# A change to a kernel

A Trainium2 kernel in raw Bass. Each change is traced through the code before it is run; then its result is given, and at the end why.

## The inputs

From the reference program:

~~~python
D_MODEL = 2048
BATCH = 1
SEQ = 256
DEPTH = 1
PLE_DIM = 256
ATTN_HEADS = 16
ATTN_KV_HEADS = 4
ATTN_HEAD_DIM = 64
ATTN_GROUP = ATTN_HEADS // ATTN_KV_HEADS
ATTN_Q_WIDTH = ATTN_HEADS * ATTN_HEAD_DIM
ATTN_KV_WIDTH = ATTN_KV_HEADS * ATTN_HEAD_DIM
WINDOW = 128
ATTN_BLOCK = 128
ROPE_THETA = 10000.0
HGRN_WIDTH = D_MODEL // 2
HGRN_EXPAND = 128
HGRN_HEADS = HGRN_WIDTH // HGRN_EXPAND
HGRN_DK = HGRN_EXPAND
HGRN_DV = HGRN_WIDTH // HGRN_HEADS
HGRN_CHUNK = 64
D_FF = ((8 * D_MODEL + 3 * 256 - 1) // (3 * 256)) * 256
RMS_EPS = 1e-6
IN_SIZES = (ATTN_Q_WIDTH, ATTN_KV_WIDTH, ATTN_KV_WIDTH,
            HGRN_HEADS * HGRN_DK, HGRN_HEADS * HGRN_DK, HGRN_HEADS * HGRN_DV, HGRN_HEADS * HGRN_DV,
            D_MODEL, D_MODEL)
IN_WIDTH = sum(IN_SIZES)
HEAD_DIM = 128
N_HEADS_A = 8
N_HEADS_B = 8
MIX_WIDTH = (N_HEADS_A + N_HEADS_B) * HEAD_DIM
KV_RANK = 256
IDX_HEADS = 16
IDX_DIM = 64
TOPK_MAX = 256
N_BUCKETS = 32
MAX_DISTANCE = 128
D_FF_2 = 5632
EPS = 1e-6
def setup_inputs(seed=0):
    out = dict(first_inputs(seed))
    for name, value in second_inputs(seed + 1).items():
        if name != "x":
            out[name + "_2"] = value
    return out
def setup_inputs(seed=0):
    import zlib
    import numpy as np
    out = dict(_drawn_inputs(seed))
    spreads = {}
    factors = {'hgrn_gnorm': 3.204,
     'g_mix_post': 3.331,
     'g_ffn_pre': 3.302,
     'g_ffn_post': 4.448,
     'g_ple_pre': 8.0,
     'g_ple_post': 4.571,
     'kv_norm_g_2': 8.0,
     'fgate_b_2': 64.0,
     'norm1_g_2': 5.098,
     'norm2_g_2': 8.0,
     'conv_b_2': 7.944,
     'final_g_2': 7.93}
    for name, (base, spread) in spreads.items():
        noise = np.random.default_rng([zlib.crc32(name.encode()), seed]).standard_normal(out[name].shape)
        drawn = base * np.exp(spread * noise) if base else spread * noise
        out[name] = __import__('jax').numpy.asarray(drawn.astype(out[name].dtype))
    for name, factor in factors.items():
        out[name] = (out[name] * factor).astype(out[name].dtype)
    return out
~~~

## The kernel

This version passes the check below. Parts that the changes do not touch are left out, as marked.

~~~python
from contextlib import ExitStack
import numpy as np
import concourse.bass as bass
from concourse import mybir
F32 = mybir.dt.float32
F32R = mybir.dt.float32r
U8 = mybir.dt.uint8
I32 = mybir.dt.int32
ALU = mybir.AluOpType
ACT = mybir.ActivationFunctionType
AX = mybir.AxisListType
P = 128
T = 256
D = 2048
NC = D // P
DFF = 5632
NF = DFF // P
UT = 8
UW = UT * P
RAW = 4
SPL = 3
LOOK = 2
NU = 8
PARTS = [(0, 15), (15, 30), (30, 44)]
EPS = 1e-6
# ... lines 26 to 29 left out
LEVELS = [64, 32, 16, 8, 4, 2, 1]
# ... lines 31 to 33 left out
    at, out = 0, {}
# ... lines 35 to 60 left out
def block2_columns():
# ... lines 62 to 69 left out
    m[64:80] = range(BIW, BIW + 16)
    m[96:104] = range(FB, FB + 8)
# ... lines 72 to 110 stand in the diff
        for i in range(8):
            mix2 += [("w_in_2", (name, i), c) for c in range(NC)]
# ... lines 113 to 123 left out
class Queue:
    def __init__(self, sem):
        self.sem, self.items, self.count, self.seen = sem, [], 0, {}
    def waits(self, waits):
# ... lines 128 to 139 left out
        walk(list(waits))
        return list(need.values())
    def __call__(self, fn, *waits, mark=True):
        need = self.waits(waits)
        if mark:
            self.count += 1
        self.items.append((need, fn, (self.sem, 1) if mark else None))
        return (self.sem, self.count) if mark else None
    def dma(self, fn, sem, *waits):
        self.items.append((self.waits(waits), fn, (sem, 16)))
# ... lines 150 to 158 left out
        self.ap, self.free, self.held = ap, [], False
# ... lines 160 to 162 left out
    def next(self):
        self.n += 1
        return self.slots[(self.n - 1) % len(self.slots)]
# ... lines 166 to 168 left out
        for _ in self.slots:
# ... lines 170 to 175 left out
        s.held, s.free = False, free
class Later:
    r = None
def program(nc, d, out):
    ctx = ExitStack()
    with ctx:
# ... lines 182 to 185 left out
        pe, act, dve, pool, sp = (Queue(sem(n)) for n in ("s_pe", "s_act", "s_dve", "s_pool", "s_sp"))
        raw = sb("raw", [P, RAW, UW])
        hi = sb("hi", [P, SPL, UW], F32R)
        lo = sb("lo", [P, SPL, UW], F32R)
        X = sb("X", [P, NC, T])
        XS = sb("XS", [P, NC, 2 * T], F32R)
        HS = sb("HS", [P, 16, 2 * T], F32R)
        prm = sb("prm", [P, NPRM])
        cst = sb("cst", [P, NCST])
        lvl = sb("lvl", [P, len(LEVELS) + 1, P], U8)
# ... lines 196 to 200 left out
        small = sb("small", [P, 96])
        ARENA = 14848
        arena = sb("arena", [P, ARENA])
        banks = [ctx.enter_context(nc.psum_tensor(f"bank{i}", [P, 512], F32)) for i in range(8)]
        W = Ring([b[:, :] for b in banks[0:3]])
        S = [Slot(b[:, :]) for b in banks[3:8]]
# ... lines 207 to 214 left out
        def col(name, i=0, rows=slice(0, P)):
            a = PCOL[name][0] + i
            return prm[rows, a:a + 1]
        def const(name, a=0, b=None, rows=slice(0, P)):
            lo_, hi_ = CCOL[name]
            return cst[rows, lo_ + a:(hi_ if b is None else lo_ + b)]
        ident = const("ident")
        ones = const("ones", 0, P)
        def load(queue, name, dst, src, *waits):
            s = sem(name)
            queue.dma(lambda e: e.dma_start(dst, src), s, *waits)
            return (s, 16)
        def tt(o, a, b, op):
            return lambda e: e.tensor_tensor(o, a, b, op)
        def stt(o, a, s, b, op0, op1):
            return lambda e: e.scalar_tensor_tensor(out=o, in0=a, scalar=s, in1=b, op0=op0, op1=op1)
        def ts(o, a, s1, s2, op0, op1=None):
            if op1 is None:
                return lambda e: e.tensor_scalar(o, a, s1, None, op0)
            return lambda e: e.tensor_scalar(o, a, s1, s2, op0, op1)
        def cp(o, a):
            return lambda e: e.tensor_copy(o, a)
        def acp(o, a):
            return lambda e: e.copy(o, a)
        def fn_(o, a, f, scale=1.0, bias=None, accum=None):
            def go(e):
                kw = {}
                if bias is not None:
                    kw["bias"] = bias
                if accum is not None:
                    kw["accum_out"] = accum
                return e.activation(o, a, f, scale=scale, **kw)
            return go
        def mm(o, l, r, start, stop):
            return lambda e: e.matmul(o, l, r, start=start, stop=stop, skip_group_check=True)
# ... lines 250 to 252 left out
        unit_src, tile_unit = [], []
        for name, n in phases:
            base = len(unit_src)
            unit_src += [(name, i) for i in range(units_of(n))]
# ... lines 257 to 269 stand in the diff
        def step():
            for g in list(tasks):
                if next(g, "end") == "end":
                    tasks.remove(g)
            for g in list(sides):
                if next(g, "end") == "end":
                    sides.remove(g)
        def settle(cond):
            n = 0
            while not cond():
                step()
                n += 1
                assert n < 500, "nothing moves"
        def finish():
# ... lines 284 to 315 stand in the diff
            s = TMP.take()
            t = act(acp(s.ap, bank.ap[:, T:2 * T]), tok, s.free)
# ... lines 318 to 329 left out
        def evict_u(bank, tok, r=None):
# ... lines 331 to 373 left out
        def rms(squares, n, bank):
            r = RT.next()
            p = bank.ap[:, 0:T]
            s, t = squares.end
# ... lines 378 to 386 stand in the diff
                while squares.left:
                    yield
                holder.r = rms(squares, n, bank)
                yield
            return go()
        def table(tok_list, tensor, base=0):
            def rhs(i):
# ... lines 394 to 412 stand in the diff
        hg_area = [region(0, HB), region(HB, HB)]
        a_arg = [region(o_ + 1024 * i, 1024) for i in range(2)]
        a_qk = [region(o_ + 1024 * (2 + i), 1024) for i in range(2)]
        a_st = region(o_ + 4096, 1024)
# ... lines 417 to 420 left out
        a_ka = [region(at0 + 2048 + 256 * i, 256) for i in range(2)]
        a_vt = region(at0 + 2560, 512).rearrange("p (t n) -> p t n", t=2)
        a_cos = region(at0 + 3072, 256)
        a_sin = region(at0 + 3328, 256)
        a_s = [region(at0 + 3584 + 768 * i, 768).rearrange("p (h n) -> p h n", h=2) for i in range(2)]
        a_pt = [region(at0 + 5120 + 768 * i, 768).rearrange("p (h n) -> p h n", h=2) for i in range(2)]
# ... lines 427 to 439 stand in the diff
        c2 = float(np.array([np.float32(TWO_PI - c1).view(np.uint32) & np.uint32(0xFFFFF000)], np.uint32).view(np.float32)[0])
        c3 = float(np.float32(TWO_PI - c1 - c2))
        def turn(dst, shift, t):
# ... lines 443 to 446 left out
            t = dve(stt(rr, nn, -c2, rr, ALU.mult, ALU.add), t)
            t = dve(stt(rr, nn, -c3, rr, ALU.mult, ALU.add), t)
            t = dve(ts(rr, rr, float(TWO_PI * shift), 3.1415925, ALU.add, ALU.min), t)
# ... lines 450 to 461 stand in the diff
        lbt = {}
        def bounds_side():
# ... lines 464 to 467 left out
            tb = dve(tt(e1, lb1, mx, ALU.subtract), t)
            ta = act(fn_(e0, e0, ACT.Exp), ta)
            tb = act(fn_(e1, e1, ACT.Exp), tb)
# ... lines 471 to 474 left out
            lbt["t"] = dve(ts(oml, lbs, -1.0, 1.0, ALU.mult, ALU.add), t)
        sides.append(bounds_side())
# ... lines 477 to 483 stand in the diff
            for _ in range(4):
                yield
            t = pe(mm(S[4].ap[0:8, :], t5c, oh, True, True), t_oh, S[4].free)
# ... lines 487 to 491 left out
        kv = {}
        def ev_rope(key, outs, i):
# ... lines 494 to 527 left out
        def ev_turned(dst, r, free, done):
            def go(bank, tok):
                u, t = yield from evict_u(bank, tok, r)
                yield
                yield from turned(u, t, dst, S[4], free, done)
            return go
        def softmax(s_ap, H, tok, sc_, sink=None):
# ... lines 535 to 545 left out
            for h in range(H):
                for i in range(2):
                    part = s_ap[:, h, P * i:P * i + P * (i + 1)]
# ... lines 549 to 555 left out
            t6 = dve(lambda e: e.reciprocal(sm, sm), t5)
            for i in range(2):
                w = P * (i + 1)
                part = s_ap[:, :, P * i:P * i + w]
                t7 = dve(tt(part, part, sm[:, i * H:i * H + H].unsqueeze(2).to_broadcast([P, H, w]), ALU.mult), t6)
            yield
            return t7
        def turn_probs(s_ap, pt_ap, bks, tok, free):
            for h, b in enumerate(bks):
                for i, c in enumerate((0, P, 2 * P)):
                    t = pe(tr(b.ap[:, i * P:(i + 1) * P], s_ap[:, h, c:c + P], ident), tok, b.free)
            yield
            for h, b in enumerate(bks):
                t2 = act(acp(pt_ap[:, h, :], b.ap[:, 0:3 * P]), t, free)
                b.free = [t2]
            yield
            return t, t2
        ya_tok, yh_tok = [None] * 8, [None] * 8
        att = {"left": 2}
        att_done = []
# ... lines 576 to 581 stand in the diff
                while not all(k in kv for k in (("q", 2 * gp), ("q", 2 * gp + 1), "k", ("v", 0), ("v", 1))):
                    yield
                for i, b in enumerate(bks):
                    g = 2 * gp + i
                    for (q0, kn, o) in ((0, P, 0), (P, 2 * P, P)):
                        for half in range(2):
                            t = pe(mm(b.ap[:, o:o + kn], a_qa[g][half][rows, q0:q0 + P], a_ka[half][rows, 0:kn],
                                      half == 0, half == 1), kv["q", g], kv["k"], b.free)
# ... lines 590 to 610 left out
        htok, hdone, h_on = {}, {}, {}
        def ev_hf(h):
            f, i = h // 4, h % 4
            def go(bank, tok):
                u, t = yield from evict_u(bank, tok, pre)
# ... lines 616 to 622 stand in the diff
                tb = act(fn_(k, u.ap, ACT.Sigmoid, scale=-1.0), t)
                U.give(u, [tb])
# ... lines 625 to 629 left out
        def ev_hq(h):
            f, i = h // 4, h % 4
            def go(bank, tok):
# ... lines 633 to 637 left out
                ta = act(fn_(s.ap, u.ap, ACT.Sigmoid), t, s.free)
                yield
                while f and att["left"]:
# ... lines 641 to 654 stand in the diff
        stages = [128] + LEVELS + [0]
        def hgrn_side(f):
            A = hh[f]
# ... lines 658 to 662 left out
            prior = [att_done, hdone.get(0)]
# ... lines 664 to 670 left out
            for i, h in enumerate(heads):
# ... lines 672 to 674 left out
                tb = dve(lambda e, w=w: e.tensor_tensor_scan(a_bf[:, w], const("ones"), a_arg[1][:, w], 0.0,
# ... lines 676 to 678 left out
            toks = [htok[h, x] for h in heads for x in ("q", "k", "v")]
            at = [{} for _ in stages]
            qk_free = [prior, prior]
            arg_free = [prior, [tb]]
            def differences(n):
                m = stages[n]
                if m:
# ... lines 686 to 692 stand in the diff
                    g = a_arg[n % 2].rearrange("p (n w) -> p n w", w=2 * m)
                    act(fn_(g[:, :, m:2 * m], g[:, :, m:2 * m], ACT.Exp), at[n]["d"])
                    at[n]["e"] = act(fn_(g[:, :, 0:m], g[:, :, 0:m], ACT.Exp, scale=-1.0), at[n]["d"])
# ... lines 696 to 704 left out
            def sums(n):
                m = stages[n]
                qk = a_qk[n % 2]
                left, right, tk = (qk, qk, at[n]["p"]) if m else (A["k"], A["q"], toks)
                pair = S[0:2] if n % 2 else S[2:4]
                if m == 128:
# ... lines 711 to 716 stand in the diff
                            x = (4 * k + i) * P
                            t = pe(mm(b.ap[:, i * P:(i + 1) * P], left[:, x:x + P], right[:, x:x + P], True, True),
                                   tk, b.free)
                at[n]["s"] = t
                qk_free[n % 2] = [t]
            def places(n):
                m = stages[n]
                pair = S[0:2] if n % 2 else S[2:4]
                t = at[n]["s"]
                if m == 128:
# ... lines 727 to 740 stand in the diff
                for k, fstep in enumerate(steps):
# ... lines 742 to 747 stand in the diff
            sqs = []
            for k in range(2):
                b = S[k]
# ... lines 751 to 760 left out
            for k, (tk, b) in enumerate(sqs):
                oq = A["q"][:, 512 * k:512 * k + 512]
                sqb = a_arg[0][:, 512 * k:512 * k + 512]
# ... lines 764 to 767 left out
            for k, (t5_, sqb, oq) in enumerate(sqs):
                b = S[2 + k]
                sqs[k] = (pe(mm(b.ap, ones, sqb, True, True), t5_, b.free), sqb, oq)
# ... lines 771 to 782 stand in the diff
                yield
            hdone[f] = [t, hdone["pv"]]
        def ev_hg(h):
            def go(bank, tok):
                u, t = yield from evict_u(bank, tok, pre)
                yield
                while not U.has():
# ... lines 790 to 803 left out
        ga_tok = [None] * NC
        def ev_ga(n):
            def go(bank, tok):
                t = yield from evict_to(bank, tok, X[:, n, :], x_free, pre)
# ... lines 808 to 819 stand in the diff
            for i in range(2):
                group(xrhs, NC, ev_rope(("q", g), a_qa[g], i))
        for f in range(2):
            for ev in (ev_hf, ev_hq, ev_hi):
# ... lines 824 to 834 stand in the diff
            def go(bank, tok):
                u, t = yield from evict_u(bank, tok, pre)
                yield
                gbs[n] = (act(fn_(u.ap, u.ap, ACT.Sigmoid), t), u)
            return go
# ... lines 840 to 846 stand in the diff
        mx_tok = [None] * NC
        def ev_wb(n):
            def go(bank, tok):
                u, t = yield from evict_u(bank, tok)
                while n not in gbs:
                    yield
# ... lines 853 to 864 stand in the diff
            while m_tok[n] is None:
                yield
            mx_tok[n] = yield from split_to(XS[:, n, :], X[:, n, :], None, m_tok[n], last_gb)
# ... lines 868 to 872 left out
        ER = region(NC * T + 2 * T, NC * T).rearrange("p (c t) -> p c t", c=NC)
        er_tok = [None] * NC
        arena1 = [att_done, hdone[0], hdone[1], yh_tok[7]]
# ... lines 876 to 889 stand in the diff
            def go(bank, tok):
                t = yield from evict_to(bank, tok, Y[:, n, :], free)
                t2 = squares.add(Y[:, n, :], t)
                yield
                y_tok[n] = dve(ts(Y[:, n, :], Y[:, n, :], col(gname, n), None, ALU.mult), t2)
            return go
        def add_post(squares, gnext, xs_free, x_tok, filler):
            finish_tasks()
# ... lines 898 to 903 stand in the diff
                t = dve(tt(Y[:, c, :], Y[:, c, :], r.ap, ALU.mult), r.tok, y_tok[c])
                t = pool(tt(X[:, c, :], X[:, c, :], Y[:, c, :], ALU.add), t, x_tok)
                h, l = XS[:, c, 0:T], XS[:, c, T:2 * T]
# ... lines 907 to 914 stand in the diff
                for c in range(NC):
                    nxt.add(X[:, c, :], toks[c])
                    if c % 4 == 3:
                        yield
            tasks.append(squares_later())
            return nxt, toks
        def add_low(toks, c, xs_free):
            t, t2, h, l, g = toks[c]
            toks[c] = dve(stt(l, X[:, c, :], g, h.bitcast(F32), ALU.mult, ALU.subtract), t2, xs_free)
        def no_filler(i):
            pass
        post = Squares()
        p_tok = []
        t_x = None
        for n in range(NC):
            last = group(table(mx_tok, XS), NC, ev_post(n, "g_mix_post", post, arena1))
            if n == 0:
# ... lines 932 to 940 stand in the diff
            hs_tok = [None] * 16
            last_up = [None]
            def pair(i, free):
                slot = i % 16
                eg, eu = mid(i, slot, free, hs_tok)
# ... lines 946 to 954 stand in the diff
                    made += 1
                def rhs_h(i, a=a):
# ... lines 957 to 963 stand in the diff
            while not U.has():
# ... lines 965 to 994 left out
            def go(bank, tok):
                if pi == 0:
                    y_tok[n] = yield from evict_to(bank, tok, Y[:, n, :], y_tok[n])
                    return
                u, t = yield from evict_u(bank, tok)
                t = dve(tt(Y[:, n, :], Y[:, n, :], u.ap, ALU.add), t, y_tok[n])
                U.give(u, [t])
                if pi == 2:
                    t = post1.add(Y[:, n, :], t)
                    yield
                    t = dve(ts(Y[:, n, :], Y[:, n, :], col("g_ffn_post", n), None, ALU.mult), t)
                y_tok[n] = t
            return go
        last_up, hs_free = ffn(nxt, xs_tok, pre1, mid1, down1, last_wb)
# ... lines 1009 to 1022 stand in the diff
                u, t = yield from evict_u(bank, tok, pre2)
                yield
                t = act(fn_(u.ap, u.ap, ACT.Sigmoid), t)
                yield
                while er_tok[n] is None:
                    yield
                t = dve(tt(Y[:, n, :], u.ap, ER[:, n, :], ALU.mult), t, er_tok[n], free)
                U.give(u, [t])
                t = post2.add(Y[:, n, :], t)
                yield
                y_tok[n] = dve(ts(Y[:, n, :], Y[:, n, :], col("g_ple_post", n), None, ALU.mult), t)
# ... lines 1034 to 1043 stand in the diff
        b_bk = b_iq
        b_bq = region(2048, 2048).rearrange("p (c t) -> p c t", c=8)
# ... lines 1046 to 1065 left out
        ar_free = [xs_tok, y_tok]
# ... lines 1067 to 1108 left out
        def ev_plain(key, o, free, scale=None, r=pre3):
            def go(bank, tok):
                plain[key] = yield from evict_to(bank, tok, o, free, r, scale)
            return go
        def ev_wait(key, o, wait, free, scale=None):
            def go(bank, tok):
                while wait not in mt:
                    yield
                plain[key] = yield from evict_to(bank, tok, o, mt[wait], pre3, scale)
# ... lines 1118 to 1149 left out
            def go(bank, tok):
                u, t = yield from evict_u(bank, tok, pre3)
                yield
                aq_tok[i] = yield from split_to(HS[:, 8 + i, :], u.ap, None, t, last)
                U.give(u, [aq_tok[i]])
# ... lines 1155 to 1258 left out
            def go(bank, tok):
                u, t = yield from evict_u(bank, tok)
                yield
                mix_tok[h] = yield from split_to(HS[:, h, :], u.ap, None, t, tok)
                U.give(u, [mix_tok[h]])
            return go
        def fox_side(w):
# ... lines 1266 to 1269 left out
            for h in range(w, 8, 4):
# ... lines 1271 to 1289 left out
                pe(mm(o[:, P:T], v0, pa[:, 0, P:2 * P], True, False), mark=False)
                t2 = pe(mm(o[:, P:T], v1, pa[:, 0, 2 * P:3 * P], False, True))
                pt_free = [t2]
# ... lines 1293 to 1302 stand in the diff
        for i in range(2):
            group(rhs, NC, ev_kv(i))
# ... lines 1305 to 1316 left out
        for i in range(8):
            group(rhs, NC, ev_wait(("bk", i), b_bk[:, i, :], "iq_read", None))
# ... lines 1319 to 1332 left out
            def go(bank, tok):
                y_tok[n] = yield from evict_to(bank, tok, Y2[:, n, :], [mt["dsa", 0], mt["dsa", 1]])
            return go
        xs_tok = [None] * NC
        xs_free = last
        sq2 = Squares()
        def ev_o1(n):
            def go(bank, tok):
                u, t = yield from evict_u(bank, tok)
                t = dve(tt(u.ap, u.ap, Y2[:, n, :], ALU.add), t, y_tok[n])
                t = dve(tt(X[:, n, :], X[:, n, :], u.ap, ALU.add), t)
                U.give(u, [t])
                yield
                sq2.add(X[:, n, :], t)
                xs_tok[n] = yield from split_to(XS[:, n, :], X[:, n, :], col("norm2", n), t, xs_free)
# ... lines 1348 to 1382 left out
            def go(bank, tok):
                u, t = yield from evict_u(bank, tok)
                x_tok[n] = t = dve(tt(X[:, n, :], X[:, n, :], u.ap, ALU.add), t, x_tok[n])
                U.give(u, [t])
                if pi == 2:
                    yield
                    sq3.add(X[:, n, :], t)
# ... lines 1390 to 1434 left out
    freq = np.float32(10000.0) ** (-half / np.float32(32))
    put("freq", np.tile(freq.astype(np.float32), 4)[:, None])
# ... lines 1437 to 1458 left out
    for i, (name, key, c) in enumerate(tiles):
        u, pos = i // UT, i % UT
# ... lines 1461 to 1463 left out
        elif name in ("w_uv_2",):
            w[u, :, pos, :] = m[key][c * P:(c + 1) * P, :]
        elif name in cols:
# ... lines 1467 to 1491 left out
    for name, src in (("g_mix_pre", "g_mix_pre"), ("g_mix_post", "g_mix_post"), ("g_ffn_pre", "g_ffn_pre"),
                      ("g_ffn_post", "g_ffn_post"), ("g_ple_pre", "g_ple_pre"), ("g_ple_post", "g_ple_post"),
                      ("norm1", "norm1_g_2"), ("norm2", "norm2_g_2"), ("kvg", "kv_norm_g_2"),
                      ("gnorm", "hgrn_gnorm"), ("cb", "conv_b_2")):
# ... lines 1496 to 1515 left out
~~~

## The check

Each version is built for the chip and then run in the instruction-level simulator with its race detector on. The run must end, and the outputs must be finite and agree with the reference within bounds. A version can fail by a data race, a semaphore race, a deadlock, NaN or inf, wrong values, a read of memory that it has not written, or a refusal by the build. The simulator fills memory that was never written with NaN and refuses most reads of bytes that still belong to an earlier tile.

## Change 1, to the kernel above

~~~diff
--- before.py
+++ after.py
@@ -72,39 +72,47 @@
     out["misc",] = m
     return out
 def tile_lists():
-    mix1 = []
-    keys = [("k", 0), ("k", 1), ("v", 0), ("v", 1)]
+    def abreast(name, keys):
+        return [(name, key, c) for c in range(NC) for key in keys]
+    mix1 = abreast("w_in", [("k", 0), ("k", 1), ("v", 0)])
+    keys = [("v", 1)]
     for g in range(4):
         keys += [("q", g, 0), ("q", g, 1)]
     for half in range(2):
         for name in ("hf", "hq", "hi"):
             keys += [(name, 4 * half + i) for i in range(4)]
-    keys += [("ga", i) for i in range(12)] + [("hg", i) for i in range(8)] + [("ga", i) for i in range(12, 16)]
+    keys += [("ga", i) for i in range(16)]
     for key in keys:
         mix1 += [("w_in", key, c) for c in range(NC)]
     for n in range(NC):
+        mix1 += [("w_attn_branch", n, c) for c in range(8)]
+    for h in range(8):
+        mix1 += [("w_in", ("hg", h), c) for c in range(NC)]
+    for n in range(NC):
         mix1 += [("w_in", ("gb", n), c) for c in range(NC)]
-        mix1 += [("w_attn_branch", n, c) for c in range(8)]
         mix1 += [("w_hgrn_branch", n, c) for c in range(8)]
     for n in range(NC):
         mix1 += [("w_out", n, c) for c in range(NC)]
     def ffn(up, down):
-        out, made = [], 0
+        out, made = abreast(up, [0, NF, 1]) + [(up, NF + 1, c) for c in range(NC)], 2
         for a, b in PARTS:
             while made < min(b + 1, NF):
                 out += [(up, made, c) for c in range(NC)]
                 out += [(up, NF + made, c) for c in range(NC)]
                 made += 1
             for n in range(NC):
-                out += [(down, n, c) for c in range(a, b)]
+                if (b, n) == (NF, 0):
+                    out += [(down, m, c) for c in range(a, b) for m in range(3)]
+                elif b != NF or n > 2:
+                    out += [(down, n, c) for c in range(a, b)]
         return out
     def proj(a, b):
         return [("w_ple_proj", n, c) for n in range(a, b) for c in range(2)]
-    mix1 += proj(0, 7)
-    ple = proj(7, NC)
-    ple += [("w_ple_gate", n, c) for n in range(NC) for c in range(NC)]
-    mix2 = []
-    keys = [("misc",)] + [("iq", i) for i in range(8)] + [("kv", i) for i in range(2)] + [("aq", i) for i in range(8)]
+    mix1 += proj(0, 8)
+    ple = proj(8, NC) + abreast("w_ple_gate", range(3))
+    ple += [("w_ple_gate", n, c) for n in range(3, NC) for c in range(NC)]
+    mix2 = abreast("w_in_2", [("misc",), ("iq", 0), ("iq", 1)])
+    keys = [("iq", i) for i in range(2, 8)] + [("kv", i) for i in range(2)] + [("aq", i) for i in range(8)]
     for key in keys:
         mix2 += [("w_in_2", key, c) for c in range(NC)]
     for name in ("bq", "bk", "bv"):
@@ -257,13 +265,19 @@
             tile_unit += [(base + i // UT, i % UT) for i in range(n)]
         raw_sem = [sem(f"s_raw{i}") for i in range(RAW)]
         lo_tok, pe_unit = {}, {}
-        state = {"split": 0, "tile": 0, "unit": -1}
+        state = {"fetch": 0, "split": 0, "tile": 0, "unit": -1}
         sides, tasks = [], []
+        def fetch_unit(u):
+            name, i = unit_src[u]
+            r = u % RAW
+            src = d[name][i]
+            state["fetch"] += 1
+            sp.dma(lambda e: e.dma_start(raw[:, r, :], src), raw_sem[r], lo_tok[u - RAW] if u >= RAW else None)
         def split_unit(u):
-            name, i = unit_src[u]
             r, s = u % RAW, u % SPL
-            src = d[name][i]
-            sp.dma(lambda e: e.dma_start(raw[:, r, :], src), raw_sem[r], lo_tok[u - RAW] if u >= RAW else None)
+            state["split"] += 1
+            if state["fetch"] == u:
+                fetch_unit(u)
             free = pe_unit[u - SPL] if u >= SPL else None
             t = act(acp(hi[:, s, :], raw[:, r, :]), (raw_sem[r], 16 * (u // RAW + 1)), free)
             lo_tok[u] = dve(tt(lo[:, s, :], raw[:, r, :], hi[:, s, :].bitcast(F32), ALU.subtract), t, free)
@@ -284,32 +298,39 @@
             settle(lambda: not tasks and not sides)
         def finish_tasks():
             settle(lambda: not tasks)
-        def group(rhs, n, evict, bank=None):
-            bank = bank or W.next()
-            settle(lambda: bank.free is not None)
-            tok = None
+        def next_tile():
+            u, pos = tile_unit[state["tile"]]
+            state["tile"] += 1
+            if u != state["unit"]:
+                state["unit"] = u
+                while state["split"] <= min(u + LOOK, len(unit_src) - 1):
+                    split_unit(state["split"])
+                step()
+            ends = state["tile"] == len(tile_unit) or tile_unit[state["tile"]][0] != u
+            part = slice(pos * P, (pos + 1) * P)
+            return hi[:, u % SPL, part], lo[:, u % SPL, part], u, ends
+        def groups(rhs, n, evicts, bks=None):
+            bks = bks or [W.next() for _ in evicts]
+            settle(lambda: all(b.free is not None for b in bks))
+            toks = [None] * len(bks)
             for i in range(n):
-                u, pos = tile_unit[state["tile"]]
-                state["tile"] += 1
-                if u != state["unit"]:
-                    state["unit"] = u
-                    while state["split"] <= min(u + LOOK, len(unit_src) - 1):
-                        split_unit(state["split"])
-                        state["split"] += 1
-                    step()
-                s = u % SPL
-                last_in_unit = state["tile"] == len(tile_unit) or tile_unit[state["tile"]][0] != u
-                ap, toks = rhs(i)
-                wh = hi[:, s, pos * P:(pos + 1) * P]
-                wl = lo[:, s, pos * P:(pos + 1) * P]
-                pe(mm(bank.ap, wh, ap, i == 0, False), lo_tok[u], toks, bank.free if i == 0 else None, mark=False)
-                last = i == n - 1
-                tok = pe(mm(bank.ap[:, T:2 * T], wl, ap[:, 0:T], False, last), mark=last or last_in_unit)
-                if last_in_unit:
-                    pe_unit[u] = tok
-            bank.free = None
-            tasks.append(evict(bank, tok))
-            return tok
+                for k, bank in enumerate(bks):
+                    wh, wl, u, ends = next_tile()
+                    ap, t = rhs(i)
+                    last = i == n - 1
+                    pe(mm(bank.ap, wh, ap, i == 0, False), lo_tok[u], t, bank.free if i == 0 else None, mark=False)
+                    toks[k] = pe(mm(bank.ap[:, T:2 * T], wl, ap[:, 0:T], False, last), mark=last or ends)
+                    if ends:
+                        pe_unit[u] = toks[k]
+            for bank, tok, evict in zip(bks, toks, evicts):
+                bank.free = None
+                tasks.append(evict(bank, tok))
+            return toks[-1]
+        def group(rhs, n, evict):
+            return groups(rhs, n, [evict])
+        def pause(n):
+            for _ in range(n):
+                yield
         def evict_to(bank, tok, o, free=None, r=None, scale=None):
             while not TMP.has():
                 yield
@@ -378,9 +399,9 @@
             pe(mm(p, ones, squares.slot.ap, True, False), squares.tok, bank.free, mark=False)
             t = pe(mm(p, ones, s.ap, False, True), t)
             squares.slot.free = s.free = [t]
-            t = act(fn_(r.ap, p, ACT.Sqrt, scale=1.0 / n, bias=const("eps")), t)
+            t = dve(ts(r.ap, p, 1.0 / n, EPS, ALU.mult, ALU.add), t, r.free)
             bank.free = [t]
-            r.tok = dve(lambda e: e.reciprocal(r.ap, r.ap), t)
+            r.tok = pool(ts(r.ap, r.ap, -0.5, None, ALU.pow), t)
             return r
         def rms_later(squares, n, bank, holder):
             def go():
@@ -394,19 +415,33 @@
                 settle(lambda: tok_list[i] is not None)
                 return tensor[:, base + i, :], tok_list[i]
             return rhs
+        def hold(queues, tok):
+            for q in queues:
+                q.items.append((q.waits([tok]), lambda e: e.nop(), None))
         t_prm = load(sp, "s_prm", prm[:, :], d["prm"])
+        t_xs = []
+        for q in range(4):
+            t_xs.append(load(sp, f"s_x{q}", X[:, 4 * q:4 * q + 4, :], d["x"][:, 4 * q:4 * q + 4, :]))
+            if q < 3:
+                fetch_unit(q)
         t_cst = load(sp, "s_cst", cst[:, :], d["cst"])
-        t_xs = [load(sp, f"s_x{q}", X[:, 4 * q:4 * q + 4, :], d["x"][:, 4 * q:4 * q + 4, :]) for q in range(4)]
-        for q in (pe, act, dve, pool):
-            q.items.append((q.waits([t_prm, t_cst]), lambda e: e.nop(), None))
+        hold((pe, act, dve, pool), t_prm)
         pre = Later()
         sq = Squares()
         xs_tok = []
-        x_read = []
+        x_free = []
         for c in range(NC):
             xs_tok.append(now(split_to(XS[:, c, :], X[:, c, :], col("g_mix_pre", c), t_xs[c // 4], None)))
-            x_read.append(sq.add(X[:, c, :], t_xs[c // 4]))
-        x_free = [xs_tok[-1], x_read[-1]]
+            if c % 4 == 2 and c < 12:
+                split_unit(c // 4)
+        hold((act, dve, pool), t_cst)
+        def squares_side():
+            for c in range(NC):
+                t = sq.add(X[:, c, :], t_xs[c // 4])
+                if c % 4 == 3:
+                    yield
+            x_free.extend([xs_tok[-1], t])
+        tasks.append(squares_side())
         xrhs = table(xs_tok, XS)
         HB = 4096
         o_ = 2 * HB
@@ -427,13 +462,11 @@
         a_ang = [region(at0 + 6656 + 256 * i, 256) for i in range(4)]
         a_pos = region(at0 + 7680, 256)
         lvl_f = region(0, 1024)
-        t_lvl = load(pool, "s_lvl", lvl_f, d["lvl"].rearrange("p n t -> p (n t)"))
+        t_lf = load(sp, "s_lvl", lvl_f, d["lvl"].rearrange("p n t -> p (n t)"))
         posi = a_pos.bitcast(I32)
-        t_pos = load(pool, "s_pos", posi, d["positions"].to_broadcast([P, T]))
-        t_lvl = dve(cp(lvl[:, :, :].rearrange("p n t -> p (n t)"), lvl_f), t_lvl)
+        t_pos = load(sp, "s_pos", posi, d["positions"].to_broadcast([P, T]))
+        t_lvl = []
         pf, ang, nn, rr = a_ang
-        t = dve(cp(pf, posi), t_pos)
-        t = dve(ts(ang, pf, const("freq"), None, ALU.mult), t)
         MAGIC = 12582912.0
         TWO_PI = 2.0 * np.pi
         c1 = 6.28125
@@ -450,12 +483,18 @@
             t = dve(ts(rr, rr, -3.1415925, None, ALU.max), t)
             return act(fn_(dst, rr, ACT.Sin), t)
         rot = {}
-        def rotation_side(t):
+        def rotation_side():
+            yield
+            yield
+            t = dve(cp(pf, posi), t_pos)
+            t = dve(ts(ang, pf, const("freq"), None, ALU.mult), t)
             yield
             t = turn(a_sin, 0.0, t)
             yield
             rot["t"] = turn(a_cos, 0.25, t)
-        sides.append(rotation_side(t))
+            yield
+            t_lvl.append(dve(cp(lvl[:, :, :].rearrange("p n t -> p (n t)"), lvl_f), t_lf))
+        sides.append(rotation_side())
         sc = small
         lb0, lb1 = prm[:, PCOL["lb"][0]:PCOL["lb"][0] + 8], prm[:, PCOL["lb"][0] + 8:PCOL["lb"][1]]
         mx, e0, e1, lbs, oml = (sc[:, 8 * i:8 * i + 8] for i in range(5))
@@ -477,7 +516,7 @@
         z = nc.dram_tensor("t5rows", [8, P, 512], F32, kind="Internal").ap()
         oh = a_st01[0:32, :]
         t5s = a_bf[0:8, 0:512]
-        t_oh = load(pool, "s_oh", oh, d["onehot"])
+        t_oh = load(sp, "s_oh", oh, d["onehot"])
         t5c = prm[0:32, PCOL["t5"][0]:PCOL["t5"][1]]
         t5 = {}
         def table_side():
@@ -576,6 +615,7 @@
         def attention_side(w):
             sa, pa, bks = a_s[w], a_pt[w], S[2 * w:2 * w + 2]
             pt_free, s_free = [], []
+            yield from pause(5 * w)
             for x in range(w, 8, 2):
                 gp, j = x // 4, x % 4
                 rows = slice(32 * j, 32 * j + 32)
@@ -616,7 +656,7 @@
                 yield
                 while f and att["left"]:
                     yield
-                free = att_done if f else [t_lvl]
+                free = att_done if f else t_lvl
                 w = slice(T * i, T * i + T)
                 k = hh[f]["k"][:, w]
                 htok[h, "s"] = act(fn_(hh[f]["b"][:, w], u.ap, ACT.Sigmoid), t, free)
@@ -641,14 +681,14 @@
                     yield
                 q = hh[f]["q"][:, T * i:T * i + T]
                 t = htok[h, "q"] = dve(stt(q, u.ap, float(P ** -0.5), s.ap, ALU.mult, ALU.mult), ta,
-                                       att_done if f else [t_lvl])
+                                       att_done if f else t_lvl)
                 U.give(u, [t])
                 U.give(s, [t])
             return go
         def ev_hi(h):
             f, i = h // 4, h % 4
             v = hh[f]["v"].rearrange("p (t n) -> p t n", t=2)[:, :, i * P:(i + 1) * P]
-            return ev_turned(v, pre, [t_lvl], lambda t: htok.__setitem__((h, "v"), t))
+            return ev_turned(v, pre, t_lvl, lambda t: htok.__setitem__((h, "v"), t))
         st4 = a_st.rearrange("p (n t) -> p n t", t=P)
         st01 = a_st01.rearrange("p (h t) -> p h t", h=4)
         stz = []
@@ -686,7 +726,7 @@
                     src = a_bf if m >= 64 else A["b"]
                     v = lambda a: a.rearrange("p (n w) -> p n w", w=2 * m)
                     mid = v(src)[:, :, m - 1:m].to_broadcast([P, 1024 // (2 * m), 2 * m])
-                    at[n]["d"] = dve(tt(v(a_arg[n % 2]), v(src), mid, ALU.subtract), tb, arg_free[n % 2])
+                    at[n]["d"] = pool(tt(v(a_arg[n % 2]), v(src), mid, ALU.subtract), tb, arg_free[n % 2])
             def decays(n):
                 m = stages[n]
                 if m:
@@ -711,6 +751,12 @@
                     for i in range(4):
                         t = pe(mm(pair[0].ap[:, i * P:(i + 1) * P], left[:, T * i:T * i + P],
                                   right[:, T * i + P:T * i + T], True, True), tk, pair[0].free)
+                elif m:
+                    for i in range(8):
+                        x = i * P
+                        now_ = right[:, x:x + P].rearrange("p (n w) -> p n w", w=2 * m)[:, :, m:2 * m]
+                        t = pe(mm(pair[0].ap[:, 64 * i:64 * i + 64], left[:, x:x + P], now_, True, True),
+                               tk, pair[0].free)
                 else:
                     for k, b in enumerate(pair):
                         for i in range(4):
@@ -727,14 +773,21 @@
                     at[n]["c"] = dve(cp(a_st01, pair[0].ap), t, prior)
                     pair[0].free = [at[n]["c"]]
                     return
-                before = at[n - 1].get("m", [None, None])
-                at[n]["m"] = []
-                mask = lvl[:, LEVELS.index(m) if m else len(LEVELS), :].unsqueeze(1).to_broadcast([P, 4, P])
+                mask = lvl[:, LEVELS.index(m) if m else len(LEVELS), :]
+                before = at[n - 1].get("c")
+                if m:
+                    v = lambda a: a.rearrange("p (n w) -> p n w", w=2 * m)[:, :, m:2 * m]
+                    o = a_st.rearrange("p (i n w) -> p i n w", i=8, w=2 * m)[:, :, :, m:2 * m]
+                    mk = v(mask).unsqueeze(1).to_broadcast([P, 8, 64 // m, m])
+                    src = pair[0].ap.rearrange("p (i n w) -> p i n w", i=8, w=m)
+                    at[n]["c"] = dve(lambda e: e.copy_predicated(o, mk, src), t, stz, t_lvl, prior, before)
+                    pair[0].free = [at[n]["c"]]
+                    return
+                mask = mask.unsqueeze(1).to_broadcast([P, 4, P])
                 for k, b in enumerate(pair):
                     o = st4[:, 4 * k:4 * k + 4, :]
-                    at[n]["c"] = dve(lambda e, o=o, b=b, mask=mask: e.copy_predicated(
-                        o, mask, b.ap.rearrange("p (n t) -> p n t", n=4)), t, stz, t_lvl, prior, before[k])
-                    at[n]["m"].append(at[n]["c"])
+                    at[n]["c"] = dve(lambda e, o=o, b=b: e.copy_predicated(
+                        o, mask, b.ap.rearrange("p (n t) -> p n t", n=4)), t, before)
                     b.free = [at[n]["c"]]
             steps = (places, sums, products, decays, differences)
             for x in range(len(stages) + len(steps) - 1):
@@ -742,6 +795,8 @@
                     n = x - (len(steps) - 1 - k)
                     if 0 <= n < len(stages):
                         fstep(n)
+                    if k == 1:
+                        yield
                 yield
             t4 = at[-1]["c"]
             vt = A["v"].rearrange("p (t n) -> p t n", t=2)
@@ -771,12 +826,9 @@
             yield
             for k, (tk, sqb, oq) in enumerate(sqs):
                 b = S[2 + k]
-                t = act(fn_(sqb, b.ap, ACT.Sqrt, scale=1.0 / P, bias=const("eps")), tk)
+                t = dve(ts(sqb, b.ap, 1.0 / P, EPS, ALU.mult, ALU.add), tk)
                 b.free = [t]
-                sqs[k] = (t, sqb, oq)
-            yield
-            for k, (tk, sqb, oq) in enumerate(sqs):
-                t = dve(lambda e, sqb=sqb: e.reciprocal(sqb, sqb), tk)
+                t = pool(ts(sqb, sqb, -0.5, None, ALU.pow), t)
                 t = dve(stt(oq, oq, col("gnorm"), sqb, ALU.mult, ALU.mult), t)
                 for i2 in range(2):
                     h_on[4 * f + 2 * k + i2] = (t, oq[:, T * i2:T * i2 + T])
@@ -808,12 +860,12 @@
                 yield
                 ga_tok[n] = act(fn_(X[:, n, :], X[:, n, :], ACT.Sigmoid), t)
             return go
-        group(xrhs, NC, ev_rope("k", a_ka, 0))
-        group(xrhs, NC, ev_rope("k", a_ka, 1))
+        def ev_v(i):
+            return ev_turned(a_vt[:, :, i * P:(i + 1) * P], pre, None, lambda t: kv.__setitem__(("v", i), t))
+        groups(xrhs, NC, [ev_rope("k", a_ka, 0), ev_rope("k", a_ka, 1), ev_v(0)])
+        hold((pe,), t_cst)
         tasks.append(rms_later(sq, D, S[4], pre))
-        for i in range(2):
-            group(xrhs, NC, ev_turned(a_vt[:, :, i * P:(i + 1) * P], pre, None,
-                                      lambda t, i=i: kv.__setitem__(("v", i), t)))
+        group(xrhs, NC, ev_v(1))
         for w in range(2):
             sides.append(attention_side(w))
         for g in range(4):
@@ -824,11 +876,7 @@
                 for i in range(4):
                     group(xrhs, NC, ev(4 * f + i))
             sides.append(hgrn_side(f))
-        for n in range(12):
-            group(xrhs, NC, ev_ga(n))
-        for h in range(8):
-            group(xrhs, NC, ev_hg(h))
-        for n in range(12, 16):
+        for n in range(NC):
             group(xrhs, NC, ev_ga(n))
         gbs = {}
         def ev_gb(n):
@@ -840,7 +888,7 @@
         def ev_wa(n):
             def go(bank, tok):
                 u, t = yield from evict_u(bank, tok)
-                t = dve(tt(X[:, n, :], X[:, n, :], u.ap, ALU.mult), t, ga_tok[n])
+                ga_tok[n] = t = dve(tt(X[:, n, :], X[:, n, :], u.ap, ALU.mult), t, ga_tok[n])
                 U.give(u, [t])
             return go
         m_tok = [None] * NC
@@ -853,12 +901,15 @@
                 tg, g = gbs[n]
                 t = dve(tt(u.ap, u.ap, g.ap, ALU.mult), t, tg)
                 U.give(g, [t])
-                m_tok[n] = dve(tt(X[:, n, :], X[:, n, :], u.ap, ALU.add), t)
+                m_tok[n] = dve(tt(X[:, n, :], X[:, n, :], u.ap, ALU.add), t, ga_tok[n])
                 U.give(u, [m_tok[n]])
             return go
+        for n in range(NC):
+            group(table(ya_tok, HS), 8, ev_wa(n))
+        for h in range(8):
+            group(xrhs, NC, ev_hg(h))
         for n in range(NC):
             last_gb = group(xrhs, NC, ev_gb(n))
-            group(table(ya_tok, HS), 8, ev_wa(n))
             last_wb = group(table(yh_tok, HS, 8), 8, ev_wb(n))
         assert not sides
         def merged_split(n):
@@ -876,14 +927,24 @@
         t_p = load(pool, "s_p", pbuf, d["p"], arena1)
         def p_split(slot, free):
             return [now(split_to(HS[:, slot + i, :], pbuf[:, i, :], None, t_p, free)) for i in range(2)]
-        def ev_er(n):
-            def go(bank, tok):
-                yield
-                yield
-                yield
-                yield
-                er_tok[n] = yield from evict_to(bank, tok, ER[:, n, :], arena1)
-            return go
+        def proj(n, slot, bank):
+            for k in range(2):
+                o = bank.ap[:, T * k:T * k + T]
+                for c in range(2):
+                    wh, wl, u, ends = next_tile()
+                    h, l = HS[:, slot + c, 0:T], HS[:, slot + c, T:2 * T]
+                    pe(mm(o, wh, h, c == 0, False), lo_tok[u], p_tok, bank.free, mark=False)
+                    pe(mm(o, wh, l, False, False), mark=False)
+                    t = pe(mm(o, wl, h, False, c == 1))
+                    if ends:
+                        pe_unit[u] = t
+            def evict():
+                yield from pause(3)
+                er_tok[n] = er_tok[n + 1] = act(
+                    acp(ER[:, n:n + 2, :].rearrange("p c t -> p (c t)"), bank.ap), t, arena1)
+                bank.free = [er_tok[n]]
+            bank.free = None
+            tasks.append(evict())
         Y = region(0, NC * T).rearrange("p (c t) -> p c t", c=NC)
         y_tok = [None] * NC
         def ev_post(n, gname, squares, free):
@@ -898,6 +959,8 @@
             filler(0)
             r = rms(squares, D, S[4])
             filler(1)
+            filler(2)
+            filler(3)
             nxt = Squares()
             toks = []
             for c in range(NC):
@@ -907,8 +970,9 @@
                 g = col(gnext, c)
                 t2 = act(fn_(h, X[:, c, :], ACT.Identity, scale=g), t, xs_free)
                 toks.append((t, t2, h, l, g))
-                if c:
-                    add_low(toks, c - 1, xs_free)
+                if c > 1:
+                    add_low(toks, c - 2, xs_free)
+            add_low(toks, NC - 2, xs_free)
             add_low(toks, NC - 1, xs_free)
             y_tok[:] = [toks[-1]] * NC
             def squares_later():
@@ -932,9 +996,7 @@
                 t_x = load(pool, "s_xagain", X[:, :, :], d["x"], mx_tok)
                 p_tok = p_split(14, last_wb)
         def filler1(i):
-            for n in (range(0, 4), range(4, 7))[i]:
-                bank = S[n] if n < 4 else None
-                group(table(p_tok, HS, 14), 2, ev_er(n), bank=bank)
+            proj(2 * i, 14, S[i])
         nxt, xs_tok = add_post(post, "g_ffn_pre", last, t_x, filler1)
         def ffn(nxt, xs_tok, pre, mid, down, hs_free):
             rhs = table(xs_tok, XS)
@@ -946,9 +1008,11 @@
                 hs_tok[slot] = None
                 group(rhs, NC, eg)
                 last_up[0] = group(rhs, NC, eu)
-                if i == 0:
-                    tasks.append(rms_later(nxt, D, S[4], pre))
-            made = 0
+            (g0, u0), (g1, u1) = (mid(i, i, hs_free, hs_tok) for i in range(2))
+            groups(rhs, NC, [g0, u0, g1])
+            group(rhs, NC, u1)
+            tasks.append(rms_later(nxt, D, S[4], pre))
+            made = 2
             for pi, (a, b) in enumerate(PARTS):
                 while made < min(b + 1, NF):
                     pair(made, hs_free)
@@ -957,7 +1021,11 @@
                     slot = (a + i) % 16
                     settle(lambda: hs_tok[slot] is not None)
                     return HS[:, slot, :], hs_tok[slot]
-                for n in range(NC):
+                n = 0
+                if b == NF:
+                    groups(rhs_h, b - a, [down(n, pi) for n in range(3)])
+                    n = 3
+                for n in range(n, NC):
                     hs_free = group(rhs_h, b - a, down(n, pi))
             return last_up[0], hs_free
         def gated(u, t, keep):
@@ -1009,14 +1077,10 @@
         def filler2(i):
             if i == 0:
                 p_tok[:] = p_split2
-            for n in (range(7, 11), range(11, 14))[i]:
-                bank = S[n - 7] if n < 11 else None
-                group(table(p_tok, HS, 12), 2, ev_er(n), bank=bank)
+            proj(8 + 2 * i, 12, S[i])
         p_split2 = p_split(12, hs_free)
         pre2 = Later()
         nxt, xs_tok = add_post(post1, "g_ple_pre", last_up, None, filler2)
-        for n in range(14, NC):
-            group(table(p_tok, HS, 12), 2, ev_er(n))
         post2 = Squares()
         def ev_ple(n, free):
             def go(bank, tok):
@@ -1034,10 +1098,10 @@
             return go
         rhs = table(xs_tok, XS)
         y_before = list(y_tok)
-        for n in range(NC):
+        groups(rhs, NC, [ev_ple(n, y_before) for n in range(3)])
+        tasks.append(rms_later(nxt, D, S[4], pre2))
+        for n in range(3, NC):
             last = group(rhs, NC, ev_ple(n, y_before))
-            if n == 1:
-                tasks.append(rms_later(nxt, D, S[4], pre2))
         pre3 = Later()
         nxt, xs_tok = add_post(post2, "norm1", last, None, no_filler)
         b_iq = region(0, 2048).rearrange("p (c t) -> p c t", c=8)
@@ -1293,10 +1357,9 @@
                 yield
                 mix_tok[8 + h] = yield from split_bank(HS[:, 8 + h, :], o, b, t2, mt["uv"])
             mt["fox", w] = [mix_tok[8 + h], t2]
-        group(rhs, NC, ev_misc)
-        group(rhs, NC, ev_plain(("iq", 0), b_iq[:, 0, :], ar_free))
+        groups(rhs, NC, [ev_misc] + [ev_plain(("iq", i), b_iq[:, i, :], ar_free) for i in range(2)])
         tasks.append(rms_later(nxt, D, S[4], pre3))
-        for i in range(1, 8):
+        for i in range(2, 8):
             group(rhs, NC, ev_plain(("iq", i), b_iq[:, i, :], ar_free))
             if i == 2:
                 sides.append(index_side())
~~~

### Trace

1. Hunks in order.
- `tile_lists`: new weight order, with `abreast` interleaving.
- `fetch_unit`/`split_unit`: raw slots mod 4, hi/lo slots mod 3.
- `next_tile`, `groups`: banks W (0..2).
- `rms`: Sqrt plus reciprocal becomes DVE affine plus Pool pow.
- Start: x loads interleaved with fetches, `hold`, squares as a task.
- lvl, pos and onehot loads move to sp; `t_lvl` becomes a list filled in `rotation_side`.
- `attention_side`: pause.
- `hgrn_side`: differences on Pool, half-width `sums`/`places`, extra yield, pow.
- mix: hg and wa reordered.
- `proj` replaces `ev_er`, banks S[0..3].
- `add_post`: four fillers, lows lag by two.
- `ffn`, ple and misc: triples.

2. Does weight order match use?
- `abreast` emits k0,k1,v0 for c=0, then c=1; `groups` loops i outside and banks inside, the same order. Then v1, q, hf/hq/hi, 16 ga, 16 wa of 8 tiles, 8 hg, and gb/wb pairs, as the calls stand.
- FFN: up tiles 0, NF, 1 abreast, then NF+1, against g0,u0,g1 then u1.
- `PARTS` last (30,44): columns m=0..2 interleaved over 14 c, then n=3..15, as in `down`.
- proj(0,8): pairs 0..7; `filler1` i=0..3 gives n=0,2,4,6 with k adding one. `filler2` gives 8..15. Then ple gate triple. Then misc, iq0, iq1 abreast. All agree.

3. Weight pipeline. Fetches 0,1,2 happen between x loads; splits 0,1,2 at c=2,6,10. State is then fetch=3, split=3. Unit 0's first tile finds split 3 > 2. Unit 1's tile calls `split_unit(3)`: fetch==3, so it fetches raw slot 3 with no predecessor, and the split waits `pe_unit[0]`, set on the tile with `ends`. Unit 4 reuses raw slot 0 after `lo_tok[0]`, and its ACT copy waits 16*2=32. In `proj`, `pe_unit[u] = t` follows a marked matmul. Counts hold.

4. Constants. Are `ident`/`ones` used by PE before `t_cst`? Within the first triple (48 tiles, 6 units) PE gets only the weight matmuls and `table_side`'s `mm(..., t5c, oh, ...)`, reading prm and oh. Transposes come from evictions appended after it. Evictions step only in the following `group`, behind `hold((pe,), t_cst)`. ACT, DVE and Pool hold before `squares_side`. Closed.

5. `t_lvl` empty when read? `rotation_side` appends on its sixth step. hf evictions start after k,k,v,v and eight q groups, about 24 units and a step each. The list is passed by reference and walked at issue. The lvl copy then precedes writes into region 0..1024. `x_free` works likewise; it fills on the fifth step, long before `ev_ga`.

6. `rms`. DVE reads PSUM and writes SBUF `r.ap`; Pool reads and writes SBUF only, waiting on DVE; `r.tok` is Pool's token and consumers wait on it. GpSimd touches no PSUM, as the Trainium skill's PSUM page requires. (p/n+EPS)^-0.5 equals the earlier value. The HGRN norm does the same with `sqb`, after `tk` from the PE read.

7. Half-width levels. For m=64: `right` x block viewed [P,1,128], columns 64..127, 64 outputs. m=8: [P,8,8]; m=1: [P,64,1]. Output columns 64i..64i+63, i=7 ends at 512, one bank. `o` is [P,8,64/m,m], the mask broadcast [P,8,64/m,m], the source 512 columns viewed [8,64/m,m]; all shapes match with three free dims. Queries lie in the second half of a block, so the omitted first half holds no pair of that level. Each start clears bank bits, but earlier slices are finished sums and keep data.

8. Ordering of places. Stage 1 waits stz, `t_lvl`, prior and stage 0's copy; each later stage waits `before`, a DVE token; m=0 waits `before` and so inherits those. The two final copies are disjoint and t4 is the later count on one in-order queue. The bank pair alternates; `pair[0].free` is set by each copy and used two stages later.

9. Differences on Pool. It writes `a_arg[n % 2]` with waits tb and `arg_free`; initial values are prior and [tb], so n=1 follows the scan's read. ACT exps wait `at[n]["d"]`. The lines updating `arg_free` are left out; the printed waits are closed.

10. mix reordering. `ev_wa` now stores `ga_tok[n]`, and `ev_wb` waits it before adding. wa(0) follows ga(15), so ga(0)'s sigmoid is already issued; each n keeps a distance of 16 groups. hg comes after 48 units from the first ga instead of 24, which allows for the doubled yields. `table(yh_tok...)` settles until the HGRN outputs exist, so `assert not sides` is reached with the sides drained.

11. `proj`. Bank halves at columns 0 and 256. The second start clears bits only after the first sum ended. ACT copies 512 columns into two ER rows, waiting t and arena1. `bank.free = None` is restored by the evict task, and `finish_tasks` opens the next `add_post`. S[4] stays for rms, distinct from S[0..3]. HS 14/15 reuse follows later PE work. `add_low` lag: c=2..15 handle 0..13, then 14 and 15.

12. Can a triple stall on its banks? After mix, ple and misc triples `rms_later` is appended before the fourth group. In `ffn` it is appended after `group(rhs, NC, u1)`, which takes g0's W bank again and settles on g0's eviction while `pre.r` is still None. If eviction holds the bank until r exists, `nothing moves` is asserted. The printed start of `evict_to` copies the low half at once without r; the lines that set `bank.free` are left out. The structure, scaling by r after the sum, allows early release, but nothing printed proves it. Up to four U slots are taken of a ring whose printed constant is NU = 8.

13. Weighing. Orders, shapes and tokens close. The riskiest new access is the half-width predicated copy, closed by `before` and the matching views. The remaining doubt is the bank release before r in `ffn`, on unseen lines, with hidden readers of Pool-written data second. The forecast is a pass with moderate confidence.

Verdict before the run: it passes the check (chance of passing: 66 in 100).

### Result

The version was refused by the build.

~~~text
AssertionError: tensor_scalar on nc.gpsimd: op0=pow and op1=bypass must each be one of bypass, add, subtract, mult, max, min, is_equal, is_gt, is_ge, is_le, is_lt, the Pool engine's TENSOR_SCALAR op set (neuron-cc: NCC_IXCG966 "Instruction engine check failed (Pool)"; a bit-vector op pair is a Vector-engine-only form there, NCC_IBIR766). not_equal and the bit-vector ops run on nc.vector.tensor_scalar; divide, pow, mod and abs_max on neither engine's tensor_scalar
  line 1480, in program: @block.gpsimd
  line 1482, in _: pool.emit(eng)
  line 162, in emit: ins = fn(eng)
  line 241, in <lambda>: return lambda e: e.tensor_scalar(o, a, s1, None, op0)
~~~

## Trying a fix

The message refuses `op0=pow` with `op1=bypass` in a `tensor_scalar` on `nc.gpsimd`. Its frame at line 241 is the branch of `ts` for `op1 is None`. The change added two such calls on `pool`: `ts(r.ap, r.ap, -0.5, None, ALU.pow)` in `rms` and the same form on `sqb` in the HGRN norm. Both would be refused. Step 6 checked the operands' memory and the algebra, but not the engine's op set. The message also bars `pow` from `tensor_scalar` on the Vector engine, so moving the calls to `dve` cures nothing. A repair can supply the inverse root with other ops. The kernel's earlier `Sqrt` and `reciprocal` do so at both places; the legal DVE multiply-add, with its early bank release, stays.

~~~diff
--- before.py
+++ after.py
@@ -402,5 +402,6 @@
             t = dve(ts(r.ap, p, 1.0 / n, EPS, ALU.mult, ALU.add), t, r.free)
             bank.free = [t]
-            r.tok = pool(ts(r.ap, r.ap, -0.5, None, ALU.pow), t)
+            t = act(fn_(r.ap, r.ap, ACT.Sqrt), t)
+            r.tok = dve(lambda e: e.reciprocal(r.ap, r.ap), t)
             return r
         def rms_later(squares, n, bank, holder):
@@ -829,5 +830,6 @@
                 t = dve(ts(sqb, b.ap, 1.0 / P, EPS, ALU.mult, ALU.add), tk)
                 b.free = [t]
-                t = pool(ts(sqb, sqb, -0.5, None, ALU.pow), t)
+                t = act(fn_(sqb, sqb, ACT.Sqrt), t)
+                t = dve(lambda e, sqb=sqb: e.reciprocal(sqb, sqb), t)
                 t = dve(stt(oq, oq, col("gnorm"), sqb, ALU.mult, ALU.mult), t)
                 for i2 in range(2):
~~~

No printed `pow` remains. Each chain runs DVE, ACT, DVE, every step waiting on the previous token, and every wait names work already issued, so it adds no cycle. `r.tok` becomes a DVE token again, and `sqb` is bound in its lambda against the loop. No memory is added. The refusal came while the Pool queue was emitted, so the race check has not yet judged the Pool differences, half-width copies or reordered groups; those carry most of the risk. Chance of passing: 66 in 100.

The patched version passed the check.

The pass confirms that the opcode at these two places was the only thing the check held against this version, and it covers the Pool differences, half-width copies and regrouped tiles as patched; the patched version was not run on a chip. The patch cures the fault for the check. It gives up the move of the root off ACT and onto Pool. Neither hunk was tested alone.

## Why change 1 failed

The rule comes from the message: Pool's `tensor_scalar` takes a fixed set of ops, and `pow` belongs to neither Pool's form nor the Vector engine's. The build applies it to each call, before ordering or timing matters. Before the change, `rms` and the HGRN norm took their roots with an ACT activation and a DVE `reciprocal`, so neither call met the rule. Which of the two calls was refused first is not named.

On a chip. The build refuses this version, so no program exists and nothing reaches a chip.

The trace in hindsight. Step 6 missed the fault by an omission. It says "Pool reads and writes SBUF only, waiting on DVE" and that "(p/n+EPS)^-0.5 equals the earlier value", and both statements hold. Memory, token and arithmetic were tested; whether `tensor_scalar` on Pool takes `ALU.pow` was assumed. The step then waved through the second use: "The HGRN norm does the same with `sqb`".

The diff printed the evidence: two new `pool(ts(..., ALU.pow))` calls in place of `ACT.Sqrt` and `reciprocal`. The other instruction that the change moves to Pool is a `tensor_tensor` subtract. Knowing the engine's op set would have decided it before the run; without it, step 6 should have left the legality of the op open.

Step 12 named a possible stall in `ffn`, with `rms_later` appended after `group(rhs, NC, u1)`. The patched version keeps that order and passes, so the stall does not occur. Step 13 ranked this doubt first and never listed the opcode.

To carry over. When a change moves arithmetic to Pool's `tensor_scalar` or introduces a new `op0` or `op1`, check that exact op against that engine's op set, separately from its memory access and its tokens. By this message `pow` fails in Pool's `tensor_scalar`, and moving it to the Vector engine's `tensor_scalar` is no way out.
